# A change to a kernel

A Trainium2 kernel in raw Bass. Each change is traced through the code before it is run; then its result is given, and at the end why.

## The inputs

From the reference program:

~~~python
D_MODEL = 1024
BATCH = 1
SEQ = 512
DEPTH = 1
EPS = 1e-6
D_MIX = D_MODEL
HG_HEADS = 4
HG_DK = 128
HG_DV = 128
HG_WIDTH = HG_HEADS * HG_DV
HG_CHUNK = 64
NSA_HEADS = 8
NSA_KV_GROUPS = 2
NSA_HD = 64
NSA_WIDTH = NSA_HEADS * NSA_HD
NSA_KV = NSA_KV_GROUPS * NSA_HD
CMP_BLOCK = 32
CMP_STRIDE = 16
CMP_HIDDEN = 256
SEL_BLOCK = 64
N_SEL = 16
WINDOW = 512
Q_BLOCK = 128
ROPE_THETA = 10000.0
N_EXPERTS = 64
TOP_K = 8
N_GROUPS = 8
TOPK_GROUPS = 4
EXPERT_HIDDEN = 256
SHARED_HIDDEN = 256
ROUTED_SCALE = 2.5
EXPERT_BLOCK = 128
IN_SPLITS = (HG_WIDTH,) * 4 + (NSA_WIDTH,) + (NSA_KV,) * 6 + (3 * NSA_HEADS,)
IN_COLS = 4 * HG_WIDTH + NSA_WIDTH + 6 * NSA_KV + 3 * NSA_HEADS
DEPTH_2 = 2
HEAD_DIM = 64
N_Q_HEADS = 8
N_KV_HEADS = 2
ATTN_WIDTH = N_Q_HEADS * HEAD_DIM
KV_WIDTH = N_KV_HEADS * HEAD_DIM
LRU_HEADS = 4
LRU_WIDTH = LRU_HEADS * HEAD_DIM
CONV_GROUPS = 4
CONV_WIDTH = CONV_GROUPS * HEAD_DIM
MIX_WIDTH = ATTN_WIDTH + LRU_WIDTH + CONV_WIDTH
WINDOW_2 = 128
def setup_inputs(seed=0):
    out = dict(first_inputs(seed))
    for name, value in second_inputs(seed + 1).items():
        if name != "x":
            out[name + "_2"] = value
    return out
def setup_inputs(seed=0):
    import zlib
    import numpy as np
    out = dict(_drawn_inputs(seed))
    spreads = {}
    factors = {'norm1_g': 2.745,
     'hg_norm_g': 5.719,
     'cmp_pos_k': 8.0,
     'cmp_b1_k': 44.363,
     'cmp_b1_v': 43.662,
     'attn_sinks_2': 3.595,
     'lru_gate_a_b_2': 25.472,
     'lru_gate_x_b_2': 8.0,
     'g_final_2': 8.108,
     'cmp_pos_v': 6.705,
     'norm2_g': 3.924}
    for name, (base, spread) in spreads.items():
        noise = np.random.default_rng([zlib.crc32(name.encode()), seed]).standard_normal(out[name].shape)
        drawn = base * np.exp(spread * noise) if base else spread * noise
        out[name] = __import__('jax').numpy.asarray(drawn.astype(out[name].dtype))
    for name, factor in factors.items():
        out[name] = (out[name] * factor).astype(out[name].dtype)
    return out
~~~

## The kernel

This version passes the check below. Parts that the changes do not touch are left out, as marked.

~~~python
from contextlib import ExitStack, contextmanager
import numpy as np
import concourse.bass as bass
from concourse import mybir
F32 = mybir.dt.float32
F32R = mybir.dt.float32r
I32 = mybir.dt.int32
U32 = mybir.dt.uint32
BF16 = mybir.dt.bfloat16
ACT = mybir.ActivationFunctionType
ALU = mybir.AluOpType
AX = mybir.AxisListType
P = 128
S = 512
D = 1024
KD = D // P
TT = S // P
EPS = 1e-6
HEADS = 4
N_CMP, CMP_STRIDE, CMP_BLOCK = 31, 16, 32
E, TOPK, GROUPS, TOPG = 64, 8, 8, 4
# ... lines 22 to 25 left out
AHEAD = 6
FT = 22
NEG = -1e30
F0, Q0, KC, VC, KS, KW, VS, VW, NQ0, HI0, G0 = 0, 4, 8, 9, 10, 11, 12, 13, 14, 18, 22
IN_TILES = 26
IN_TILES_2 = 16
VEC_COLS = [
# ... lines 33 to 47 left out
VEC, NVEC = offsets(VEC_COLS)
CON, NCON = offsets(CONST_COLS)
class Chain:
    def __init__(self, eng, sem, base=0):
        self.eng, self.sem, self.base, self.n = eng, sem, base, 0
    def __call__(self, ins):
        self.n += 1
        ins.then_inc(self.sem, 1)
        self.eng.wait_ge(self.sem, self.base + self.n)
# ... lines 57 to 64 left out
    CHUNK = 1024
    def __init__(self, k, w, at, row, b, out, wk, slots=2, name=""):
        self.nc, self.w, self.at, self.row, self.b, self.out = k.nc, w, at, row, b, out
        self.slots, self.wk = slots, wk
        self.dots = k.sb(f"mod{name}_dots", [P, KD])
        self.loaded = [k.sem(f"mod{name}_loaded{s}") for s in range(slots)]
        self.summed, self.finished = k.sem(f"mod{name}_rows_summed"), k.sem(f"mod{name}_finished")
# ... lines 72 to 74 left out
    def load(self, dma, g, pieces):
        for i in pieces:
            dma.wait_ge(self.summed, KD * g + i + 1)
            dma.dma_start(self.wk[:, i % self.slots, :],
                          self.w[bass.ds(KD * g + (KD * self.at + i), 1)].rearrange("a p k -> (a p) k"))\
                .then_inc(self.loaded[i % self.slots], 16)
# ... lines 81 to 94 left out
LOG_EXP = "natural_log_exp_and_others"
# ... lines 96 to 99 left out
        self.loaded = [k.sem(f"loaded{s}") for s in range(2)]
        self.high_done, self.low_done, self.used = k.sems("high_done low_done used")
# ... lines 102 to 104 left out
    def load(self, sp, n, s, src):
        if not (isinstance(n, int) and self.base + n < 2):
            sp.wait_ge(self.low_done, n + self.base - 1)
        dst = self.raw[:, self.slot(s)]
        if len(src.shape) == 3:
            dst = dst.rearrange("p (a n) -> p a n", a=src.shape[1])
        sp.dma_start(dst, src).then_inc(self.loaded[self.slot(s)], 16)
    def split_high(self, act, r, s):
        n, q = 2 * r + s, self.slot(s)
        act.wait_ge(self.loaded[q], 16 * (r + (self.base + s) // 2 + 1))
        if not (isinstance(n, int) and self.base + n < 2):
            act.wait_ge(self.used, n + self.base - 1)
        self.nc.scalar.activation(self.high[:, q], self.raw[:, q], ACT.Copy).then_inc(self.high_done, 1)
    def split_low(self, dve, r, s):
        q = self.slot(s)
        dve.wait_ge(self.high_done, 2 * r + (s + self.base + 1))
        self.nc.vector.tensor_tensor(self.low[:, q], self.raw[:, q], self.high[:, q].bitcast(F32), ALU.subtract)\
            .then_inc(self.low_done, 1)
# ... lines 123 to 127 left out
    def ready(self, pe, r, s):
        pe.wait_ge(self.low_done, 2 * r + (s + self.base + 1))
    def part(self, s, c):
        return self.high[:, self.slot(s), c], self.low[:, self.slot(s), c]
class Root:
    def __init__(self, k, g, scale, sq, ps, made, name="root"):
        self.k, self.nc, self.g, self.scale, self.sq, self.ps, self.made = k, k.nc, g, scale, sq, ps, made
        self.squared, self.paired, self.summed, self.logged, self.rooted = (
            k.sem(f"{name}_{x}") for x in ("squared", "paired", "summed", "logged", "rooted"))
    def before(self, dve):
        if self.scale is None:
            self.nc.vector.tensor_copy(self.k.pre[:], self.g)
        else:
            self.nc.vector.scalar_tensor_tensor(out=self.k.pre[:], in0=self.scale, scalar=1.0, in1=self.g, op0=ALU.add, op1=ALU.mult)
    def square(self, act, n):
        if n == 0:
            self.nc.scalar.preload_act_table_set(LOG_EXP)
        act.wait_ge(self.made, n + 1)
        self.nc.scalar.activation(self.sq[n], self.k.xT[:, n, :], ACT.Square).then_inc(self.squared, 1)
# ... lines 147 to 156 left out
    def sum_each(self, pe):
        for n in range(KD):
            pe.wait_ge(self.squared, n + 1)
            mm = self.nc.tensor.matmul(self.ps, self.k.ones[:], self.sq[n], start=n == 0, stop=n == KD - 1)
        mm.then_inc(self.summed, 5)
    def root(self, act):
        act.wait_ge(self.summed, 5)
        self.nc.scalar.activation(self.k.rstd[:], self.ps, ACT.Ln, bias=self.k.eps[:, 0:1], scale=1.0 / D).then_inc(self.logged, 1)
        act.wait_ge(self.logged, 1)
        self.nc.scalar.activation(self.k.rstd[:], self.k.rstd[:], ACT.Exp, scale=-0.5).then_inc(self.rooted, 1)
def idle_products(k, pe, bank):
    k.nc.tensor.matmul(bank, k.ones[:], k.xT[:, 0, :], start=True, stop=True)
class Apply:
    def __init__(self, k, xn, parts, shift):
        self.k, self.nc, self.xn, self.parts, self.shift = k, k.nc, xn, parts, shift
        self.xn_ready, self.high_done, self.low_done = k.sems("xn_ready h_high h_low")
    def multiply_first(self, pe, banks, part, idle):
        idle_products(self.k, pe, idle)
        mm, (high, low) = self.nc.tensor.matmul, self.parts
# ... lines 176 to 187 left out
    def scalar(self, act):
        for n in range(KD):
            act.wait_ge(self.xn_ready, n + 1)
            self.nc.scalar.activation(self.parts[0][:, n, :], self.xn[n], ACT.Identity, bias=self.shift[:, n:n + 1])\
                .then_inc(self.high_done, 1)
# ... lines 193 to 218 left out
    def split_high(self, nc, act, r, s, j):
        act.wait_ge(self.up_in[s][j], 16 * (r + 1))
        nc.scalar.activation(self.high[:, j].rearrange("p k n -> p (k n)"), self.raw[:, s, j], ACT.Copy).then_inc(self.w_high, 1)
    def split_low(self, nc, dve, r, s, j):
        dve.wait_ge(self.w_high, 4 * r + 2 * s + j + 1)
        nc.vector.tensor_tensor(self.low[:, j].rearrange("p k n -> p (k n)"), self.raw[:, s, j],
                                self.high[:, j].rearrange("p k n -> p (k n)").bitcast(F32), ALU.subtract).then_inc(self.w_low, 1)
# ... lines 226 to 229 left out
class Tables:
# ... lines 231 to 234 left out
        self.block, self.is_here, self.of_block = k.sb("block", [P, TT, E]), k.sb("is_here", [P, TT, E], BF16), k.sb("of_block", [P, TT, 11, E], BF16)
# ... lines 236 to 239 left out
        self.ps = k.psum("table", 1)
        self.here, self.found, self.compared, self.done, self.ready = (
            k.sem(n) for n in ("here", "found", "compared", "table_done", "table_ready"))
# ... lines 243 to 279 left out
    def scale(self, n):
        return self.table[:, bass.ds(n, 1), 2:3].rearrange("p a q -> p (a q)")
class Kernel:
    def __init__(self, nc, t):
        self.nc, self.t = nc, t
        sb = nc.alloc_sbuf_tensor
        self.xT = sb("xT", [P, KD, S], F32)
        self.vec = sb("vec", [P, NVEC], F32)
        self.con = sb("con", [P, NCON], F32)
        self.ones = sb("ones", [P, P], F32)
        self.eps = sb("eps", [P, 1], F32)
        self.mod_first, self.mod_all = sb("mod", [P, 48], F32), sb("mod_all", [P, 144], F32)
        self.mod = self.mod_first
        self.pre = sb("pre", [P, KD], F32)
        self.decay = sb("decay", [P, 4], F32)
        self.lb, self.oml = sb("lb", [P, HEADS], F32), sb("oml", [P, HEADS], F32)
        self.rstd = sb("rstd", [P, S], F32)
        self.c_row = sb("c_row", [P, D], F32)
# ... lines 298 to 301 left out
    def stage(self, name):
        self.stages += 1
        self.tag = f"{name}{self.stages}_"
        with self.nc.cleanup_on_exit():
            yield
    def sem(self, name):
        return self.nc.alloc_semaphore(self.tag + name)
    def sems(self, names):
        return [self.sem(n) for n in names.split()]
    def sb(self, name, shape, dt=F32):
        return self.nc.alloc_sbuf_tensor(self.tag + name, shape, dt)
    def psum(self, name, banks):
        return self.nc.alloc_psum_tensor(self.tag + name + "_psum", [P, banks, S], F32)
    def v(self, name, a=0, b=None):
        lo, hi = VEC[name]
        return self.vec[:, lo + a:(hi if b is None else lo + b)]
# ... lines 318 to 419 stand in the diff
                self.nc.sbuf_tensor(f"h_low_{name}", [P, KD, S], F32R) as low:
            yield high, low
    def mm3(self, out, w, x, start, stop):
        mm = self.nc.tensor.matmul
        mm(out, w[0], x[0], start=start, stop=False)
        mm(out, w[0], x[1], start=False, stop=False)
        return mm(out, w[1], x[0], start=False, stop=stop)
    def feed_forward(self, layer, sub, then, beside=None, late=False):
        nc, m = self.nc, 24 * sub
        w_gu, w_dn = (self.t[f"ffn{1 + sub // 2}_{x}"][layer] for x in ("gu", "dn"))
        with nc.sbuf_tensor(f"sq_f{layer}{sub}", [P, KD, S], F32) as sq:
# ... lines 431 to 433 left out
    def second_mod(self, at, wk, slots=2, name=""):
        return Modulation(self, self.t["w_mod"], at, self.c_row[:], self.v("b_mod"), self.mod_all[:], wk, slots, name)
    def gated_layer(self, h, sq, shift, gate, w_gu, w_dn, then, beside=None, late=False):
        nc, xT, w = self.nc, self.xT, self.weights
        HALF = FT // 2
        ALL = FT + HALF
        next_g, next_scale, next_w = then
        with self.stage("ffn"):
            with nc.sbuf_tensor(self.tag + "scratch", [P, 2 * FT, S], F32) as scratch:
# ... lines 443 to 445 left out
            half = self.sb("half", [P, KD])
            ps = self.psum("ps", 8)
            norm = Apply(self, [scratch[:, n, :] for n in range(KD)], h, shift)
            rounds = 0
            if beside:
                at = CON["cos"][0]
                wk = self.con[:, at:at + 2 * Modulation.CHUNK].rearrange("p (s n) -> p s n", s=2)
                rounds, mod = beside[1], self.second_mod(beside[0], wk)
            gate_ps, silu_done, hid_done, hid_seen, hid_high_done, hid_low_done, half_done, out_done, added = self.sems(
                "gate_products silu_done hidden_done hidden_seen hidden_high_done hidden_low_done half_done out_done added")
            root = Root(self, next_g, next_scale, [sq[:, n, :] for n in range(KD)], ps[:, 0, :], added)
# ... lines 457 to 461 left out
            with nc.Block() as block:
# ... lines 463 to 570 left out
                    def split(r, s):
                        w.split_high(act, r, s)
# ... lines 573 to 598 left out
                def _(pool):
                    def hidden_high(r, s):
                        pool.wait_ge(hid_done, 2 * r + s + 3)
                        pool.sem_inc(hid_seen, 1)
                        nc.gpsimd.tensor_copy(hid_high[:, bass.ds(2 * r + s, 1), :].rearrange("p a t -> p (a t)"), sg[:, s, :])\
                            .then_inc(hid_high_done, 1)
                    in_pairs(pool, FT, hidden_high)
                @block.vector
                def _(dve):
                    dve.sem_inc(hid_done, 2)
                    def split(r, s):
                        w.split_low(dve, r, s)
                    def finish(r, s):
# ... lines 612 to 616 left out
                        part = lambda x: x[:, bass.ds(n, 1), :].rearrange("p a t -> p (a t)")
# ... lines 618 to 655 left out
                    for n in range(KD):
# ... lines 657 to 659 left out
                        nc.vector.scalar_tensor_tensor(out=xT[:, n, :], in0=ps[:, n, :], scalar=half[:, n:n + 1],
                                                       in1=xT[:, n, :], op0=ALU.mult, op1=ALU.add).then_inc(added, 1)
                    dve.sem_inc(w.used, 1)
                    if next_w:
                        w.split_both(dve, ALL + 1)
        w.base += ALL
    def first_mixer(self):
        nc, t, xT = self.nc, self.t, self.xT
        with ExitStack() as ctx:
# ... lines 669 to 678 stand in the diff
            kk, at = kk_at[:, 0:HEADS, :], kk_at[:, HEADS:, :]
            ctx.enter_context(self.stage("mix"))
            mod_rows = self.sb("mod_rows", [P, 2, Modulation.CHUNK])
            ptc, tmp = self.sb("ptc", [P, 2, TT, P]), self.sb("tmp", [P, S])
            wg, wgh, wgl = (self.sb(n, [P, KD, 24], dt) for n, dt in (("wg", F32), ("wg_high", F32R), ("wg_low", F32R)))
            w2, pos, hid = self.sb("w2", [P, 2, 2, 64]), self.sb("pos", [P, 2, 16]), self.sb("hid", [P, 2, 2, 2 * N_CMP])
# ... lines 685 to 690 stand in the diff
            items = [(qt, [(g, j) for g in range(2) for j in js], b) for qt in (3, 2, 1, 0)
# ... lines 692 to 696 left out
            flat = lambda x: x.rearrange("p n t -> p (n t)")
            q = proj[:, Q0:Q0 + HEADS, :]
# ... lines 699 to 733 left out
            (f_done, k_done, mm_done, grown, levels_out, roped, pc_zeroed, cmp_scored, cmp_masked, cmp_exp, cmp_scaled, cmp_turned,
             cmp_copied, hid_done) = self.sems(
                "f_done k_done mm_done grown levels_out roped pc_zeroed cmp_scored cmp_masked cmp_exp cmp_scaled cmp_turned cmp_copied "
                "hid_done")
            v_zeroed = self.sem("v_zeroed")
            (scores, masked, topped, expd, scaled, turned, copied, products, out_high, out_low, rooted, normed, hg_out, hg_high,
             hg_low, out_used, out_done, added) = self.sems(
                "scores masked topped expd scaled turned copied products out_high out_low rooted normed hg_out hg_high hg_low "
                "out_used out_done added")
            mod_a = Modulation(self, t["w_ada"], 2, first_row, self.v("b_ada"), self.mod_first[:], mod_rows[:], 2, "a")
            mod_b = self.second_mod(0, mod_rows[:], 2, "b")
            mod_c = self.second_mod(1, w.raw[:, (OUT + 2) % 2].rearrange("p (s n) -> p s n", s=2), 2, "c")
# ... lines 746 to 752 stand in the diff
                def _(sp):
                    def load(n):
                        if n in RAW:
                            src = t[f"w1_{RAW[n][0]}"][RAW[n][1]]
                        elif n < OUT:
                            src = t["w_in"][PIECE.index(n)]
# ... lines 759 to 770 stand in the diff
                    sp.wait_ge(evacuated, VC + 1)
                    for n in range(2):
                        for g in range(2):
                            rows = slice(64 * g, 64 * g + 64)
                            sp.dma_start(x[0:64, n, g, :], proj[rows, KC + n, 0:S - 16]).then_inc(x_loaded, 16)
                            sp.dma_start(x[64:128, n, g, :], proj[rows, KC + n, 16:S]).then_inc(x_loaded, 16)
                    for n in range(8, ALL - 2):
                        load(n)
                    sp.wait_ge(mod_c.summed, KD + mod_c.slots)
                    for n in range(ALL - 2, ALL):
# ... lines 781 to 786 stand in the diff
                    pool.wait_ge(x_loaded, 128)
                    nc.gpsimd.memset(flat(proj[:, KC:KC + 2, :]), 0.0).then_inc(pc_zeroed, 1)
                    for g in range(2, 4):
                        mod_a.load(pool, g, range(KD))
                    pool.wait_ge(mod_a.summed, 4 * KD + 2)
                    mod_b.load(pool, 0, range(KD))
                    pool.wait_ge(w.low_done, OUT + 1)
                    mod_c.load(pool, 0, range(KD))
                    pool.wait_ge(hg_out, HEADS)
                    mod_d.load(pool, 0, range(KD))
                @block.tensor
                def _(pe):
                    mm, turn_tile = nc.tensor.matmul, nc.tensor.transpose
                    ident = self.c("ident")
                    def free(name):
# ... lines 802 to 818 stand in the diff
                            m.then_inc(tile_done, 1)
                    def gate_tile():
                        pe.wait_ge(wg_low, 1)
                        pe.wait_ge(evacuated, GATES - 2)
# ... lines 823 to 825 left out
                        m.then_inc(tile_done, 1)
                    def level(i):
                        if i == 0:
                            pe.wait_ge(k_done, 1)
                            pe.wait_ge(evacuated, Q0 + 4)
# ... lines 831 to 886 left out
                    def compressed_scores():
                        pe.wait_ge(misc_free, misc["k_cmp"] + 1)
                        pe.wait_ge(evacuated, place(NQ0 + 3) + 1)
                        for qt in range(TT):
                            for g in range(2):
                                rows = slice(64 * g, 64 * g + 64)
                                for j in range(4):
                                    c = qt * P + j * 32
                                    m = mm(ps[:, 3 + g, c:c + N_CMP], proj[rows, NQ0 + j, qt * P:(qt + 1) * P], k_cmp[rows, :],
                                           start=True, stop=True)
                        m.then_inc(cmp_scored, 1)
                    def compressed_turn():
                        pe.wait_ge(cmp_scaled, 1)
                        pe.wait_ge(misc_free, misc["hid_v"] + 1)
                        for g in range(2):
                            for qt in range(TT):
# ... lines 903 to 910 stand in the diff
                    level(1)
# ... lines 912 to 1077 left out
                def _(act):
                    a = nc.scalar.activation
                    def split(n, tiles=0, outs=0):
                        act.wait_ge(w.loaded[n % 2], 16 * (n // 2 + 1))
                        if tiles:
                            act.wait_ge(tile_done, tiles)
                        if outs:
                            act.wait_ge(out_used, outs)
                        a(w.high[:, n % 2], w.raw[:, n % 2], ACT.Copy).then_inc(w.high_done, 1)
# ... lines 1087 to 1093 stand in the diff
                    def blocks_out(i):
                        m = 1 << (i - 1)
                        act.wait_ge(mm_done, i + 1)
                        for lo in range(0, P, 2 * m):
                            ins = a(at_chunks[lo:lo + m, :, lo + m:lo + 2 * m],
                                    ps[lo:lo + m, 3:7, :].rearrange("p b (c t) -> p (b c) t", t=P)[:, :, lo + m:lo + 2 * m], ACT.Copy)
                        ins.then_inc(levels_out, 1)
                    def gelu(n, name):
                        act.wait_ge(misc_done, misc[name] + 1)
                        for half, b in ((0, MISC), (1, 6)):
                            ins = a(hid[:, n, half, :], ps[:, b, 0:2 * N_CMP], ACT.Gelu_apprx_tanh,
                                    bias=self.v("b1_k" if n == 0 else "b1_v")[:, half:half + 1])
                        ins.then_inc(misc_free, 1)
                        act.wait_ge(misc_free, misc[name] + 1)
                        act.sem_inc(hid_done, 1)
# ... lines 1109 to 1124 stand in the diff
                    evacuate(6, scale=P ** -0.5)
                    evacuate(7, scale=P ** -0.5)
# ... lines 1127 to 1234 left out
                def _(dve):
                    v = nc.vector
                    chain = Chain(dve, chain_s)
                    def split(n):
                        if n - 1 in RAW:
                            dve.wait_ge(w.low_done, n)
                        dve.wait_ge(w.high_done, splits.index(n) + 1)
                        v.tensor_tensor(w.low[:, n % 2], w.raw[:, n % 2], w.high[:, n % 2].bitcast(F32), ALU.subtract)\
                            .then_inc(w.low_done, 1)
# ... lines 1244 to 1275 left out
                    def compressed_top():
# ... lines 1277 to 1285 left out
                        v.tensor_tensor(seen, seen, wide(ctop[:]), ALU.subtract).then_inc(cmp_masked, 1)
                    def compressed_scale():
                        dve.wait_ge(cmp_exp, 1)
                        chain(v.tensor_reduce(cden[:], seen, AX.X, ALU.add))
                        chain(v.reciprocal(cfac[:], cden[:]))
                        dve.wait_ge(misc_free, misc["turn_g"] + 1)
                        chain(v.tensor_tensor(cfac[:], cfac[:], gates[:, :, 0:8], ALU.mult))
# ... lines 1293 to 1300 stand in the diff
                    mod_b.free(dve)
                    mod_c.free(dve)
                    mod_d.free(dve)
# ... lines 1304 to 1310 stand in the diff
                    dve.wait_ge(f_done, HEADS)
                    v.tensor_scalar(flat(kk[:]), flat(f), -1.0, 1.0, ALU.mult, ALU.add).then_inc(k_done, 1)
# ... lines 1313 to 1321 left out
                    v.tensor_tensor(flat(q), flat(q), flat(f), ALU.mult).then_inc(grown, 1)
# ... lines 1323 to 1365 left out
                    dve.wait_ge(row_ready, 1)
# ... lines 1367 to 1372 left out
                    rope(NQ0 + 3, "rope_q3")
                    split(16)
# ... lines 1375 to 1380 stand in the diff
                        s = by_head(scores_of(i), i)
                        part = s[:, :, qt * P:(qt + 1) * P]
                        mask = self.c("causal").unsqueeze(1).broadcast_to([P, len(heads), P])
                        v.tensor_tensor(part, part, mask, ALU.add).then_inc(masked, 1)
                        dve.wait_ge(masked, i + 1)
                        v.tensor_reduce(top[:, 4 * i:4 * i + len(heads)], s, AX.X, ALU.max, negate=True).then_inc(topped, 1)
                    def scale(i):
# ... lines 1388 to 1395 left out
                    def out_to_low(qt):
                        dve.wait_ge(out_high, 4 - qt)
                        part = lambda z: z[:, 4:8, qt * P:(qt + 1) * P]
# ... lines 1399 to 1453 left out
    def second_mixer(self, layer, then):
        nc, t, xT, w = self.nc, self.t, self.xT, self.weights
        SLABS, OUTS = IN_TILES_2 // 2, KD // 2
        ALL = SLABS + OUTS
        next_g, next_scale, next_w = then
        STEPS, FIRST = 2 * TT, IN_TILES_2 - 2 * TT
# ... lines 1460 to 1510 left out
                    def first_piece():
                        w.ready(pe, 0, 0)
                        for mm in norm.multiply_first(pe, (ps[:, 0, :], ps[:, 1, :]),
                                                      lambda k, u: w.part(0, slice(k * 2 * P + u * P, k * 2 * P + (u + 1) * P)), ps[:, 2, :]):
                            mm.then_inc(tile_done, 1)
# ... lines 1516 to 1630 left out
                    def split(n):
                        if 2 <= n < SLABS + 2:
                            act.wait_ge(tile_done, 2 * n - 2)
                            act.sem_inc(w.used, 1)
                        w.split_high(act, 0, n)
# ... lines 1636 to 1718 left out
                    def split(n):
                        w.split_low(dve, 0, n)
# ... lines 1721 to 1833 left out
        nc, xT = self.nc, self.xT
# ... lines 1835 to 1839 left out
                def _(dve):
                    for n in range(KD):
                        nc.vector.scalar_tensor_tensor(out=out[:, n, :], in0=xT[:, n, :], scalar=self.pre[:, n:n + 1], in1=self.rstd[:],
                                                       op0=ALU.mult, op1=ALU.mult).then_inc(normed, 1)
                @block.sync
                def _(sp):
                    for n in range(KD):
                        sp.wait_ge(normed, n + 1)
                        sp.dma_start(self.t["out"][n * P:(n + 1) * P, :], out[:, n, :]).then_inc(stored, 16)
                    sp.wait_ge(stored, 16 * KD)
# ... lines 1850 to 1864 left out
        nc, xT, t = self.nc, self.xT, self.t
        M = TT * E
        shift = self.mod[:, 24:32]
# ... lines 1868 to 2064 left out
    def experts(self, hid, hT, wg, even, then, xg, gathered, late_expert, block_expert, used_pairs, weights, tables):
        nc, xT, t, w = self.nc, self.xT, self.t, self.weights
        gate, g = self.mod[:, 40:48], self.v("final_g")
        next_g, next_scale, next_w = then
        R, R_ALWAYS = NBLK // 2, E // 2
        FIRST = R_ALWAYS - AHEAD // 2
        H = KD // 2
        with self.stage("experts"):
            raw = weights.raw
            high, low = weights.high, weights.low
            with nc.sbuf_tensor(self.tag + "acc", [P, TT, D], F32) as acc:
# ... lines 2076 to 2091 left out
            gain, eps2 = self.sb("gain", [P, KD]), self.sb("eps2", [P, 1])
# ... lines 2093 to 2368 left out
                    def split(r, s, j):
                        n = 2 * r + s
                        if isinstance(n, int) and n == 0:
                            return
                        act.wait_ge(gu_done, 2 * n + j - 1)
                        weights.split_high(nc, act, r, s, j)
# ... lines 2375 to 2407 left out
                    def root(i, src, at):
                        act.wait_ge(totals, i + 1)
                        r = self.rstd[:, at]
                        a(r, src, ACT.Ln, bias=eps2[:, 0:1], scale=1.0 / D).then_inc(logged, 1)
                        act.wait_ge(logged, i + 1)
                        a(r, r, ACT.Exp, scale=-0.5)
# ... lines 2414 to 2456 left out
                    def split(r, s, j):
                        weights.split_low(nc, dve, r, s, j)
# ... lines 2459 to 2599 left out
    hq, hf, hi, hgt, nq, kc, vc, ks, vs, kw, vw, ng = (w[:, at[n]:at[n + 1]] for n in range(12))
    fm = np.concatenate([hf, hq, kc, vc, ks, kw, vs, vw, nq[:, PAIRED], hi, hgt], axis=1)
    by_row = lambda w: np.ascontiguousarray(w.T).reshape(-1, P, D)
    a = {"xT": np.ascontiguousarray(i["x"][0].T), "w_ada": by_row(i["w_ada"][0]), "w_in": pair_groups(fm),
         "c_row": np.ascontiguousarray(np.broadcast_to(i["c"], (P, D))), "c_row_2": np.ascontiguousarray(np.broadcast_to(i["c_2"], (P, D))),
         "w_gates": np.ascontiguousarray(ng.reshape(KD, P, 8, 3).transpose(1, 0, 3, 2).reshape(P, KD, 24))}
# ... lines 2606 to 2635 left out
    vecs = {
        "b_ada": i["b_ada"][0], "norm1_g": i["norm1_g"][0], "lb0": i["hg_lb_logits"][0],
        "lb1": i["hg_lb_logits"][1], "hg_norm_g": i["hg_norm_g"][0], "b1_k": i["cmp_b1_k"][0], "b1_v": i["cmp_b1_v"][0],
        "norm2_g": i["norm2_g"][0], "final_g": i["final_g"], "b_mod": i["b_mod_2"], "g_norm": i["g_norm_2"], "conv_w": i["lru_conv_w_2"], "conv_b": i["lru_conv_b_2"],
        "gate_a_b": i["lru_gate_a_b_2"], "gate_x_b": i["lru_gate_x_b_2"], "lam": i["lru_lambda_2"],
        "sc_conv_w": i["sc_conv_w_2"], "g_final": i["g_final_2"],
# ... lines 2642 to 2658 left out
        k.weights = Weights(k)
# ... lines 2660 to 2686 left out
~~~

## The check

Each version is built for the chip and then run in the instruction-level simulator with its race detector on. The run must end, and the outputs must be finite and agree with the reference within bounds. A version can fail by a data race, a semaphore race, a deadlock, NaN or inf, wrong values, a read of memory that it has not written, or a refusal by the build. The simulator fills memory that was never written with NaN and refuses most reads of bytes that still belong to an earlier tile. The race detector takes semaphore waits and drains, with what follows from them, as order. Queue order serves between TensorE's matmuls and transposes, except in the row-tile case below; on another engine it does not order a compute instruction's write after an earlier compute instruction's read, whatever the distance. It also counts as data races, when nothing orders them, two engines on one PSUM bank and 32-partition quadrant, reads included; two matmuls from different row tiles of one tiling mode into one bank and quadrant; and two Pool instructions in which different Q7 cores both read or both write the same 16 partitions, the cores being counted from each operand's start partition. A wait on an engine's compute instruction covers its earlier compute instructions. Most reads of SBUF or PSUM bytes last written under another tensor's name are refused, padding included.

## Change 1, to the kernel above

~~~diff
--- before.py
+++ after.py
@@ -318,102 +318,6 @@
     def c(self, name):
         lo, hi = CON[name]
         return self.con[:, lo:hi]
-    def start(self, next_w, first_row, second_row, row_ready):
-        nc, t, w = self.nc, self.t, self.weights
-        SLOTS, CH = 4, Modulation.CHUNK
-        with self.stage("start"):
-            wk, dots = self.sb("wk", [P, SLOTS, 2, CH]), self.sb("dots", [P, 2 * KD])
-            sq, ps = self.sb("sq", [P, KD, S]), self.psum("ps", 2)
-            e, s2, z, pos = (self.sb(x, [P, 4]) for x in "e s2 z pos".split())
-            loaded, halves = [self.sem(f"loaded{s}") for s in range(SLOTS)], [self.sem(f"half{n}") for n in range(2 * SLOTS)]
-            (vec_loaded, row_loaded, x_loaded, ones_done, there, c_ready, abs_done, lb_sub, lb_done, chain_s, summed) = self.sems(
-                "vec_loaded row_loaded x_loaded ones_done there c_ready abs_done lb_sub lb_done chain summed")
-            root = Root(self, self.v("norm1_g"), self.mod[:, 8:16], [sq[:, n, :] for n in range(KD)], ps[:, 1, :], there)
-            with nc.Block() as block:
-                @block.sync
-                def _(sp):
-                    sp.dma_start(first_row, t["c_row"]).then_inc(row_loaded, 16)
-                    sp.dma_start(self.vec[:], t["vecs"]).then_inc(vec_loaded, 16)
-                    for k in range(SLOTS):
-                        sp.dma_start(wk[:, k], t["w_ada"][k:KD + k + 1:KD].rearrange("a p n -> p a n")).then_inc(loaded[k], 16)
-                    w.load(sp, 0, 0, next_w[0])
-                    sp.dma_start(self.xT[:], t["xT"].rearrange("(n p) t -> p n t", p=P)).then_inc(x_loaded, 16)
-                    for g in range(2):
-                        for k in range(SLOTS, KD):
-                            if g == 0:
-                                sp.wait_ge(summed, 2 * (k - SLOTS) + 2)
-                            sp.dma_start(wk[:, k - SLOTS, g, :], t["w_ada"][KD * g + k]).then_inc(halves[SLOTS * g + k - SLOTS], 16)
-                    w.load(sp, 1, 1, next_w[1])
-                    sp.dma_start(self.c_row[:], t["c_row_2"]).then_inc(second_row, 16)
-                @block.gpsimd
-                def _(pool):
-                    nc.gpsimd.memset(self.eps[:], EPS).then_inc(ones_done, 1)
-                    nc.gpsimd.memset(self.ones[:], 1.0).then_inc(ones_done, 1)
-                @block.scalar
-                def _(act):
-                    act.wait_ge(row_loaded, 16)
-                    nc.scalar.activation(first_row, first_row, ACT.Silu).then_inc(c_ready, 1)
-                    act.wait_ge(vec_loaded, 16)
-                    nc.scalar.activation(e[:], self.v("lam"), ACT.Abs).then_inc(abs_done, 1)
-                    act.wait_ge(abs_done, 1)
-                    nc.scalar.activation(e[:], e[:], ACT.Exp, scale=-1.0).then_inc(abs_done, 1)
-                    act.wait_ge(lb_sub, 1)
-                    nc.scalar.activation(self.lb[:], self.lb[:], ACT.Sigmoid).then_inc(lb_done, 1)
-                    w.split_high(act, 0, 0)
-                    act.wait_ge(x_loaded, 16)
-                    act.sem_inc(there, KD)
-                    for n in range(KD):
-                        root.square(act, n)
-                    act.wait_ge(ones_done, 2)
-                    root.root(act)
-                    act.wait_ge(second_row, 16)
-                    nc.scalar.activation(self.c_row[:], self.c_row[:], ACT.Silu).then_inc(row_ready, 1)
-                @block.vector
-                def _(dve):
-                    chain, v, poly = Chain(dve, chain_s), nc.vector, self.decay
-                    dve.wait_ge(vec_loaded, 16)
-                    v.tensor_tensor(self.lb[:], self.v("lb0"), self.v("lb1"), ALU.subtract).then_inc(lb_sub, 1)
-                    dve.wait_ge(abs_done, 2)
-                    chain(v.tensor_scalar(z[:], e[:], 2.0, None, ALU.add))
-                    chain(v.reciprocal(z[:], z[:]))
-                    chain(v.tensor_tensor(z[:], z[:], e[:], ALU.mult))
-                    chain(v.tensor_tensor(s2[:], z[:], z[:], ALU.mult))
-                    chain(v.tensor_scalar(poly[:], s2[:], 2.0 / 17, 2.0 / 15, ALU.mult, ALU.add))
-                    for n in (13, 11, 9, 7, 5, 3, 1):
-                        chain(v.tensor_tensor(poly[:], poly[:], s2[:], ALU.mult))
-                        chain(v.tensor_scalar(poly[:], poly[:], 2.0 / n, None, ALU.add))
-                    chain(v.tensor_tensor(poly[:], poly[:], z[:], ALU.mult))
-                    chain(v.tensor_scalar(pos[:], self.v("lam"), -1.0, 0.0, ALU.mult, ALU.max))
-                    chain(v.tensor_tensor(poly[:], poly[:], pos[:], ALU.add))
-                    v.tensor_scalar(poly[:], poly[:], -8.0, None, ALU.mult)
-                    dve.wait_ge(lb_done, 1)
-                    v.tensor_scalar(self.oml[:], self.lb[:], -1.0, 1.0, ALU.mult, ALU.add)
-                    dve.wait_ge(c_ready, 1)
-                    def rows(k, g):
-                        x = wk[:, k % SLOTS, g, :]
-                        n = KD * g + k
-                        v.scalar_tensor_tensor(out=x, in0=x, scalar=1.0, in1=first_row, op0=ALU.mult, op1=ALU.mult,
-                                               accum_out=dots[:, n:n + 1]).then_inc(summed, 1)
-                    for k in range(SLOTS):
-                        dve.wait_ge(loaded[k], 16)
-                        for g in range(2):
-                            rows(k, g)
-                    w.split_low(dve, 0, 0)
-                    for g in range(2):
-                        for k in range(SLOTS, KD):
-                            dve.wait_ge(halves[SLOTS * g + k - SLOTS], 16)
-                            rows(k, g)
-                    dve.wait_ge(summed, 2 * KD)
-                    chain(v.tensor_tensor(self.mod[:, 0:16], dots[:], self.v("b_ada", 0, 16), ALU.add))
-                    root.before(dve)
-                @block.tensor
-                def _(pe):
-                    pe.wait_ge(ones_done, 2)
-                    pe.wait_ge(vec_loaded, 16)
-                    pe.wait_ge(loaded[SLOTS - 1], 16)
-                    for _ in range(4):
-                        nc.tensor.matmul(ps[:, 0, 0:NVEC], self.ones[:], self.vec[:], start=True, stop=True)
-                    root.sum_each(pe)
     @contextmanager
     def parts(self, name):
         with self.nc.sbuf_tensor(f"h_high_{name}", [P, KD, S], F32R) as high, \
@@ -669,10 +573,10 @@
             ctx.enter_context(self.stage("pieces"))
             w = self.weights = Weights(self)
             first_row = self.sb("first_row", [P, D])[:]
-            second_row, row_ready = self.sems("second_row row_ready")
-            self.start([t["w_in"][n].rearrange("p k n -> p (k n)") for n in range(2)], first_row, second_row, row_ready)
             tile = lambda name, shape, dt=F32: ctx.enter_context(nc.sbuf_tensor(name, shape, dt))
             with nc.sbuf_tensor("first_high", [P, KD, S], F32R) as hh, nc.sbuf_tensor("first_low", [P, KD, S], F32R) as hl:
+                pass
+            with nc.sbuf_tensor("first_xs", [P, KD, S], F32), nc.sbuf_tensor("first_squares", [P, KD, S], F32) as sq:
                 pass
             h = ctx.enter_context(self.parts("1"))
             proj, kk_at = tile("proj", [P, IN_TILES, S]), tile("kk_at", [P, 2 * HEADS, S])
@@ -685,6 +589,8 @@
             gates, k_cmp, v_cmp = self.sb("gates", [P, TT, 24]), self.sb("k_cmp", [P, N_CMP]), self.sb("v_cmp", [P, 4, P])
             ctop, cden, cfac = (self.sb(n, [P, TT, 8]) for n in ("ctop", "cden", "cfac"))
             dec = self.sb("dec", [P, HEADS * TT])
+            dots, gain = self.sb("dots", [P, 2 * KD]), self.sb("gain", [P, KD])
+            lam_e, lam_s, lam_z, lam_pos = (self.sb(x, [P, 4]) for x in "lam_e lam_s lam_z lam_pos".split())
             ps = self.psum("ps", 8)
             MISC = 7
             bank = lambda b: ps[:, b, :]
@@ -746,7 +652,17 @@
             mod_d = self.second_mod(2, kk_at[:].rearrange("p (s a) n -> p s (a n)", a=2), 4, "d")
             FIRST_BESIDE = 6
             RECURRENT = (11, 13, 15, 16)
-            norm = Apply(self, [proj[:, n, :] for n in range(IN_TILES - KD, IN_TILES)], h, self.mod[:, 0:8])
+            FIRST = 4
+            ROWS = 7
+            row_slots = [flat(proj[:, FIRST + 2 * j:FIRST + 2 * j + 2, :]) for j in range(ROWS)]
+            first_w = kk_at[:].rearrange("p (a m) t -> p a (m t)", a=2).rearrange("p a (k n) -> p a k n", k=KD)
+            hn = [proj[:, n, :] for n in range(IN_TILES - KD, IN_TILES)]
+            first_bank = lambda at_: bank(at_ if at_ < FIRST else at_ % 3)
+            row_in, x_in, first_w_in = ([self.sem(f"{name}{j}") for j in range(n)] for name, n in (("row_in", ROWS), ("x_in", 2), ("first_w_in", 2)))
+            (vec_loaded, c_loaded, ones_done, c_ready, lam_done, lb_sub, lb_done, row_summed, squared, square_sums, first_logged, first_rooted,
+             xn_made, h_made, h_high, h_low, second_row, row_ready) = self.sems(
+                "vec_loaded c_loaded ones_done c_ready lam_done lb_sub lb_done row_summed squared square_sums first_logged first_rooted "
+                "xn_made h_made h_high h_low second_row row_ready")
             root = Root(self, self.v("norm2_g"), self.mod[:, 32:40], [proj[:, n, :] for n in range(NQ0, NQ0 + 8)], bank(out_bank[0]), added)
             with nc.Block() as block:
                 @block.sync
@@ -759,12 +675,37 @@
                         else:
                             src = t["w_out"][n - OUT]
                         w.load(sp, n, n, src.rearrange("p k n -> p (k n)"))
+                    def ada(i):
+                        k, shift = i // 2, i % 2
+                        if i >= ROWS:
+                            sp.wait_ge(row_summed, i - ROWS + 1)
+                        sp.dma_start(row_slots[i % ROWS], t["w_ada"][k if shift else KD + k]).then_inc(row_in[i % ROWS], 16)
+                    def first_weights(half):
+                        ks = slice(4 * half, 4 * half + 4)
+                        for a in range(2):
+                            sp.dma_start(first_w[:, a, ks, :], t["w_in"][a][:, ks, :]).then_inc(first_w_in[half], 16)
+                    sp.dma_start(first_row, t["c_row"]).then_inc(c_loaded, 16)
+                    sp.dma_start(self.vec[:], t["vecs"]).then_inc(vec_loaded, 16)
+                    for i in range(2):
+                        ada(i)
+                    for half in range(2):
+                        sp.dma_start(xT[:, 4 * half:4 * half + 4, :],
+                                     t["xT"][4 * P * half:4 * P * (half + 1)].rearrange("(n p) t -> p n t", p=P)).then_inc(x_in[half], 16)
+                    first_weights(0)
+                    for i in range(2, 12):
+                        ada(i)
+                    first_weights(1)
+                    for i in range(12, 2 * KD):
+                        ada(i)
+                    for n in range(2):
+                        sp.sem_inc(w.loaded[n], 16)
+                    load(2)
                     sp.dma_start(wg[:], t["w_gates"]).then_inc(small_loaded, 16)
                     for n, name in enumerate("kv"):
                         sp.dma_start(w2[:, n], t[f"w2_{name}"]).then_inc(small_loaded, 16)
                         sp.dma_start(pos[:, n], t[f"pos_{name}"]).then_inc(small_loaded, 16)
-                    for n in range(2, 4):
-                        load(n)
+                    load(3)
+                    sp.dma_start(self.c_row[:], t["c_row_2"]).then_inc(second_row, 16)
                     sp.dma_start(self.con[:], t["consts"]).then_inc(con_loaded, 16)
                     for n in range(4, 8):
                         load(n)
@@ -781,6 +722,8 @@
                         load(n)
                 @block.gpsimd
                 def _(pool):
+                    nc.gpsimd.memset(self.eps[:], EPS).then_inc(ones_done, 1)
+                    nc.gpsimd.memset(self.ones[:], 1.0).then_inc(ones_done, 1)
                     for g in range(2):
                         mod_a.load(pool, g, range(KD))
                     nc.gpsimd.memset(v_cmp[:], 0.0).then_inc(v_zeroed, 1)
@@ -802,17 +745,31 @@
                         if misc[name]:
                             pe.wait_ge(misc_free, misc[name])
                         return bank(MISC)
-                    def first_piece():
-                        w.ready(pe, 0, 0)
-                        for m in norm.multiply_first(pe, (bank(0), bank(1)),
-                                                     lambda k, u: w.part(0, slice(k * 2 * P + u * P, k * 2 * P + (u + 1) * P)), bank(2)):
-                            m.then_inc(tile_done, 1)
+                    def first_tiles():
+                        pe.wait_ge(ones_done, 2)
+                        pe.wait_ge(vec_loaded, 16)
+                        for _ in range(4):
+                            mm(bank(6)[:, 0:NVEC], self.ones[:], self.vec[:], start=True, stop=True)
+                        for n in range(KD):
+                            pe.wait_ge(squared, n + 1)
+                            m = mm(bank(MISC), self.ones[:], sq[:, n, :], start=n == 0, stop=n == KD - 1)
+                        m.then_inc(square_sums, 1)
+                        idle_products(self, pe, bank(6))
+                        for k in range(KD):
+                            if k % 4 == 0:
+                                pe.wait_ge(first_w_in[k // 4], 32)
+                            pe.wait_ge(h_made, k + 1)
+                            for i in range(FIRST):
+                                m = mm(bank(i), first_w[:, i // 2, k, (i % 2) * P:(i % 2 + 1) * P], hn[k], start=k == 0, stop=k == KD - 1)
+                                if k == KD - 1:
+                                    m.then_inc(tile_done, 1)
                     def project(i, ks=range(KD)):
                         n, u, at_ = PIECE[i // 2], i % 2, place(i)
                         w.ready(pe, 0, n)
-                        if at_ >= 3:
-                            pe.wait_ge(evacuated, at_ - 2)
+                        pe.wait_ge(evacuated, at_ - 2)
                         for k in ks:
+                            if i == FIRST:
+                                pe.wait_ge(h_low, k + 1)
                             c = slice(k * 2 * P + u * P, k * 2 * P + (u + 1) * P)
                             m = self.mm3(bank(at_ % 3), w.part(n, c), (h[0][:, k, :], h[1][:, k, :]), start=k == 0, stop=k == KD - 1)
                         if KD - 1 in ks:
@@ -903,8 +860,8 @@
                                 m = turn_tile(ps[:, 5 + g, qt * P:(qt + 1) * P], pc[:, qt, 4 * g:4 * g + 4, :].rearrange("p h k -> p (h k)"),
                                               ident)
                         m.then_inc(cmp_turned, 1)
-                    first_piece()
-                    for i in range(2, 9):
+                    first_tiles()
+                    for i in range(FIRST, 9):
                         project(i)
                     level(0)
                     project(9)
@@ -1087,7 +1044,7 @@
                     def evacuate(i, func=ACT.Copy, scale=1.0):
                         at_ = place(i)
                         act.wait_ge(tile_done, at_ + 1)
-                        a(proj[:, i, :], bank(at_ % 3), func, scale=scale).then_inc(evacuated, 1)
+                        a(proj[:, i, :], first_bank(at_), func, scale=scale).then_inc(evacuated, 1)
                     def turned_tile(tile, name):
                         act.wait_ge(misc_done, misc[name] + 1)
                         a(proj[:, tile, :], bank(MISC), ACT.Copy).then_inc(misc_free, 1)
@@ -1109,16 +1066,43 @@
                     def copy_misc(out, name, cols):
                         act.wait_ge(misc_done, misc[name] + 1)
                         a(out, bank(MISC)[:, 0:cols], ACT.Copy).then_inc(misc_free, 1)
-                    norm.scalar(act)
-                    w.split_high(act, 0, 1)
+                    act.sem_inc(w.high_done, 2)
+                    act.wait_ge(c_loaded, 16)
+                    a(first_row, first_row, ACT.Silu).then_inc(c_ready, 1)
+                    act.wait_ge(vec_loaded, 16)
+                    a(lam_e[:], self.v("lam"), ACT.Abs).then_inc(lam_done, 1)
+                    act.wait_ge(lam_done, 1)
+                    a(lam_e[:], lam_e[:], ACT.Exp, scale=-1.0).then_inc(lam_done, 1)
+                    act.wait_ge(lb_sub, 1)
+                    a(self.lb[:], self.lb[:], ACT.Sigmoid).then_inc(lb_done, 1)
+                    nc.scalar.preload_act_table_set(LOG_EXP)
+                    for n in range(KD):
+                        if n % 4 == 0:
+                            act.wait_ge(x_in[n // 4], 16)
+                        a(sq[:, n, :], xT[:, n, :], ACT.Square).then_inc(squared, 1)
+                    act.wait_ge(square_sums, 1)
+                    act.wait_ge(ones_done, 1)
+                    a(self.rstd[:], bank(MISC), ACT.Ln, bias=self.eps[:, 0:1], scale=1.0 / D).then_inc(first_logged, 1)
+                    act.wait_ge(first_logged, 1)
+                    a(self.rstd[:], self.rstd[:], ACT.Exp, scale=-0.5).then_inc(first_rooted, 1)
+                    for n in range(KD):
+                        act.wait_ge(xn_made, n + 1)
+                        a(hn[n], hn[n], ACT.Identity, bias=self.mod[:, n:n + 1]).then_inc(h_made, 1)
+                        if n:
+                            act.wait_ge(h_made, n)
+                            a(h[0][:, n - 1, :], hn[n - 1], ACT.Copy).then_inc(h_high, 1)
+                    act.wait_ge(h_made, KD)
+                    a(h[0][:, KD - 1, :], hn[KD - 1], ACT.Copy).then_inc(h_high, 1)
+                    split(2)
                     act.wait_ge(small_loaded, 80)
                     a(wgh[:], wg[:], ACT.Copy).then_inc(wg_high, 1)
                     evacuate(0, ACT.Sigmoid)
                     evacuate(1, ACT.Sigmoid)
-                    split(2, 2)
                     evacuate(2, ACT.Sigmoid)
                     evacuate(3, ACT.Sigmoid)
-                    split(3, 4)
+                    split(3)
+                    act.wait_ge(second_row, 16)
+                    a(self.c_row[:], self.c_row[:], ACT.Silu).then_inc(row_ready, 1)
                     evacuate(4, scale=P ** -0.5)
                     evacuate(5, scale=P ** -0.5)
                     split(4, 6)
@@ -1293,8 +1277,38 @@
                         keep = self.c("cmp_keep").unsqueeze(1).broadcast_to([P, 8, N_CMP])
                         chain(v.tensor_tensor(seen[:, 0], seen[:, 0], keep, ALU.mult))
                         v.tensor_tensor(seen, seen, wide(cfac[:]), ALU.mult).then_inc(cmp_scaled, 1)
-                    norm.vector(dve)
-                    w.split_low(dve, 0, 1)
+                    def modulate(k):
+                        dve.wait_ge(row_summed, 2 * k + 2)
+                        v.scalar_tensor_tensor(out=self.pre[:, k:k + 1], in0=dots[:, 2 * k:2 * k + 1], scalar=self.v("norm1_g", k, k + 1),
+                                               in1=gain[:, k:k + 1], op0=ALU.mult, op1=ALU.add)
+                        chain(v.tensor_tensor(self.mod[:, k:k + 1], dots[:, 2 * k + 1:2 * k + 2], self.v("b_ada", k, k + 1), ALU.add))
+                        if k == 0:
+                            dve.wait_ge(first_rooted, 1)
+                        v.scalar_tensor_tensor(out=hn[k], in0=xT[:, k, :], scalar=self.pre[:, k:k + 1], in1=self.rstd[:],
+                                               op0=ALU.mult, op1=ALU.mult).then_inc(xn_made, 1)
+                    def low_h(n):
+                        dve.wait_ge(h_high, n + 1)
+                        v.tensor_tensor(h[1][:, n, :], hn[n], h[0][:, n, :].bitcast(F32), ALU.subtract).then_inc(h_low, 1)
+                    dve.sem_inc(w.low_done, 2)
+                    dve.wait_ge(vec_loaded, 16)
+                    v.tensor_tensor(self.lb[:], self.v("lb0"), self.v("lb1"), ALU.subtract).then_inc(lb_sub, 1)
+                    chain(v.scalar_tensor_tensor(out=gain[:], in0=self.v("b_ada", KD, 2 * KD), scalar=1.0, in1=self.v("norm1_g"),
+                                                 op0=ALU.add, op1=ALU.mult))
+                    dve.wait_ge(c_ready, 1)
+                    for i in range(2 * KD):
+                        dve.wait_ge(row_in[i % ROWS], 16 * (i // ROWS + 1))
+                        x_row = row_slots[i % ROWS]
+                        v.scalar_tensor_tensor(out=x_row, in0=x_row, scalar=1.0, in1=first_row, op0=ALU.mult, op1=ALU.mult,
+                                               accum_out=dots[:, i:i + 1]).then_inc(row_summed, 1)
+                        if i % 2:
+                            modulate(i // 2)
+                    dve.wait_ge(lb_done, 1)
+                    v.tensor_scalar(self.oml[:], self.lb[:], -1.0, 1.0, ALU.mult, ALU.add)
+                    for n in range(3):
+                        low_h(n)
+                    split(2)
+                    for n in range(3, KD):
+                        low_h(n)
                     dve.wait_ge(wg_high, 1)
                     v.tensor_tensor(wgl[:], wg[:], wgh[:].bitcast(F32), ALU.subtract).then_inc(wg_low, 1)
                     mod_a.free(dve)
@@ -1304,7 +1318,6 @@
                     forget(0)
                     forget(1)
                     mod_a.multiply(dve, 0, range(0, 2))
-                    split(2)
                     forget(2)
                     mod_a.multiply(dve, 0, range(2, 3))
                     forget(3)
@@ -1375,6 +1388,19 @@
                     mod_b.multiply(dve, 0, range(5, 7))
                     split(17)
                     mod_b.multiply(dve, 0, range(7, 8))
+                    dve.wait_ge(lam_done, 2)
+                    chain(v.tensor_scalar(lam_z[:], lam_e[:], 2.0, None, ALU.add))
+                    chain(v.reciprocal(lam_z[:], lam_z[:]))
+                    chain(v.tensor_tensor(lam_z[:], lam_z[:], lam_e[:], ALU.mult))
+                    chain(v.tensor_tensor(lam_s[:], lam_z[:], lam_z[:], ALU.mult))
+                    chain(v.tensor_scalar(self.decay[:], lam_s[:], 2.0 / 17, 2.0 / 15, ALU.mult, ALU.add))
+                    for n in (13, 11, 9, 7, 5, 3, 1):
+                        chain(v.tensor_tensor(self.decay[:], self.decay[:], lam_s[:], ALU.mult))
+                        chain(v.tensor_scalar(self.decay[:], self.decay[:], 2.0 / n, None, ALU.add))
+                    chain(v.tensor_tensor(self.decay[:], self.decay[:], lam_z[:], ALU.mult))
+                    chain(v.tensor_scalar(lam_pos[:], self.v("lam"), -1.0, 0.0, ALU.mult, ALU.max))
+                    chain(v.tensor_tensor(self.decay[:], self.decay[:], lam_pos[:], ALU.add))
+                    v.tensor_scalar(self.decay[:], self.decay[:], -8.0, None, ALU.mult)
                     def find_top(i):
                         qt, heads, _ = items[i]
                         dve.wait_ge(scores, i + 1)
~~~

### Trace

1. Hunks in order.
   - `start` is removed, with its block, its buffers (`wk`, `sq`, `ps`) and its semaphores.
   - The call goes. `first_xs` and `first_squares` are opened and closed before `h`, and `sq` is kept.
   - `dots`, `gain` and four `lam_*` tiles are added.
   - `norm` goes. `row_slots`, `first_w`, `hn`, `first_bank` and new semaphores arrive.
   - SP loads rows, xT and weights in halves, adds 16 to each `w.loaded`, then runs `load(2)` and `load(3)`.
   - Pool sets `eps` and `ones`.
   - PE gets `first_tiles` for four tiles, and `project` starts at 4.
   - `evacuate` uses `first_bank`.
   - ACT and DVE get the start work; the `decay` polynomial moves late.

2. Bytes of `row_slots`: j = 0..6 gives `proj` tiles 4..17, 1024 floats each. `hn` is tiles 18..25, so they are disjoint. `first_w` is 2*8*256 = 4096 floats, exactly `kk_at` (8*512). All are written by DMA or DVE under their own names before any read.

3. Row ring. Rows 0..6 load with no wait. Row 7 waits `row_summed >= 1`, which is row 0 done in slot 0; row 14 waits 8, which is row 7 done; row 15 waits 9. DVE waits `row_in[i % ROWS]` at 16, 32, 48. Slot 0 sees rows 0, 7, 14, never two in flight, so no wait can be met by another row's engines.

4. Does `sq` lie over something live? `first_xs` and `first_squares` have the shapes and order of `h_high_1` and `h_low_1`, so `sq` should share bytes with `h[1]`. ACT writes `sq`, PE reads it and posts `square_sums`, ACT posts `first_rooted`, and DVE waits for that in `modulate(0)`, before any `low_h`. Every `h[1]` write follows the last `sq` read, and each `h[1]` chunk is read only after `pe.wait_ge(h_low, k + 1)`.

5. PSUM. Sums go to bank 7 and idle products to bank 6. ACT's Ln reads bank 7 while PE writes bank 6, a different bank. PE then waits `h_made`, which follows the Ln, before any later use of bank 7. First tiles use banks 0..3. Tile 4 goes to bank 1 and waits `evacuated >= 2`, so tile 1 is out. Tile 5 goes to bank 2 and waits 3. Tile 6 goes to bank 0 and waits 4. Bank 3 is next used by `level(0)`, which waits `k_done` and `evacuated`. The four open groups lie in four banks, so one group's `first_mm` clears nothing of another's, as the Trainium skill's PSUM page states the zero region.

6. Weight counters. `w.loaded[0]` is 16 by SP's `sem_inc`, then 32 after `load(2)`; `split(2)` waits 16*(2//2+1) = 32. `w.loaded[1]` likewise serves `split(3)`. The DMA page of the Trainium skill advises a semaphore at 0 at first DMA use; here SP raises it before issuing the DMA, and only both increments together reach 32. `high_done` starts at 2, replacing the two former splits, and `low_done` starts at 2. `load(2)` waits 1, `load(3)` waits 2, `load(4)` waits 3, and `project(4)` waits 3. The `splits` list is in left-out lines; the number of earlier increments is unchanged. The high and low slots of pieces 0 and 1 are no longer read, so dropping the tile waits of `split(2, 2)` and `split(3, 4)` leaves no reader uncovered. `split(4, 6)` waits for tiles 4 and 5, the readers of piece 2.

7. Normalisation. `modulate(k)` waits `row_summed >= 2k+2`. `pre[k]` is followed by the chained `mod[k]`, and that wait covers both. xT is ordered because ACT waited both `x_in` before `first_rooted`. ACT waits `xn_made`, adds `mod[:, n]` in place, then waits `h_made >= n` before copying chunk n-1; the last copy waits 8. `low_h(n)` waits `h_high`. Row order: even i holds w_ada[KD+k] (scale) in `dots[2k]`, odd i holds shift. `pre = dots*g + (b+1)*g` equals (scale+1)*g. The values agree.

8. Overwrites. Tile 4 is evacuated after `tile_done >= 5`, which needs all `h_low`, hence all rows done. Later evacuations into 18..25 also follow `h_low`, so ACT's own earlier reads of `hn` are covered through DVE and PE. `kk` is written after `f_done >= HEADS`; `forget` stands in left-out lines, but it transforms tiles the last of which ACT evacuates after PE has finished `first_w`.

9. Cycle? ACT needs `lb_sub`, which DVE posts right after `vec_loaded`. DVE stops at `modulate(0)` for `first_rooted`. That needs PE's sums, which need xT, which SP issues before row 7. `load(2)` needs row 9 summed; PE's first tiles need no split. ACT's `second_row` wait needs only `load(3)` and earlier. No loop closes.

10. Removed waits. In `start`, the `oml` write was followed by waits on later row sums and by the block end. Now `v.tensor_scalar(self.oml[:], ...)` carries no increment, and `forget(0)` presumably reads it. Is there a wait on a later DVE instruction in between? `low_h` waits on ACT, `split(2)` waits `high_done`, and `wg_high` is ACT's. None visibly covers `oml`. Eight `low_h`, one split and the `wgl` subtract lie between. The Trainium skill's VectorE page says one intervening DVE op removes the stale read, and the stated check rules out queue order at any distance only for a write after a read. The reader's lines are left out, so this stays a residual risk.

11. The late `decay` chain. `lam_done >= 2` covers `lam_e`; every step but the last is chained, and the last write is unread in this stage's printed lines. `self.lb` is finished by ACT before `lb_done`. `row_ready` is now posted by ACT before evacuation 4, and DVE's wait is much later. `mod[:, 8:16]` loses its writer; its only printed reader was the removed root.

12. Names and space. The semaphore names `h_high` and `h_low` clash with nothing once `Apply` is gone here. Added SBUF is about 160 bytes before padding, while `start`'s buffers vanish. The fp32 matmul operands share a dtype, and N = 512 fits one bank.

13. Weighing: the riskiest new access is `sq` over `h[1]`, closed by `dve.wait_ge(first_rooted, 1)`. The uncovered `oml` read is the main doubt, as a data race. No certain fault was found; the forecast is a pass.

Verdict before the run: it passes the check (chance of passing: 68 in 100).

### Result

The version failed with a data race.

~~~text
RaceCondition: Single-core race (core 0)
READ(oml) without proper synchronization with prior op WRITE(oml) which is DVE instruction #43, but this READ is only synchronized with DVE instructions through #42.
Prior Instruction I-2610 : DVE TensorScalarPtr wait:S[mix2_lb_done]>=1 out=[dt.float32@oml_set:[[4, 128], [1, 4]]] in=[dt.float32@lb_set:[[4, 128], [1, 4]], -1, 1] op0=AluOpType.mult reverse0=False op1=AluOpType.add reverse1=False apply_transpose=False is_tensor_scalar_addr=False is_scalar_tensor_tensor=False is_tensor_tensor_scan=False negate_second_output=False 
Current Instruction I-2640 : DVE TensorScalarPtr wait:S[mix2_evacuated]>=1 out=[dt.float32@proj_set:[[13312, 128], [1, 512]]] in=[dt.float32@proj_set:[[13312, 128], [1, 512]], dt.float32@oml_set:[[4, 128], [1, 1]], dt.float32@lb_set:[[4, 128], [1, 1]]] op0=AluOpType.mult reverse0=False op1=AluOpType.add reverse1=False apply_transpose=False is_tensor_scalar_addr=False is_scalar_tensor_tensor=False is_tensor_tensor_scan=False negate_second_output=False  update:S[mix2_f_done]++1
~~~

## Trying a fix

Step 10 found it: I-2610 (DVE #43) is the `self.oml` write waiting `lb_done`, and I-2640, likely in `forget(0)`, reads `oml` synchronized only through #42. A repair must make DVE wait for #43; `chain` supplies this at the write, for every later reader.

~~~diff
--- before.py
+++ after.py
@@ -1304,5 +1304,5 @@
                             modulate(i // 2)
                     dve.wait_ge(lb_done, 1)
-                    v.tensor_scalar(self.oml[:], self.lb[:], -1.0, 1.0, ALU.mult, ALU.add)
+                    chain(v.tensor_scalar(self.oml[:], self.lb[:], -1.0, 1.0, ALU.mult, ALU.add))
                     for n in range(3):
                         low_h(n)
~~~

The write now increments `chain_s`, and DVE waits for that count before any `low_h` or `forget`, so #43 is complete before I-2640 issues. The wait depends only on the instruction just issued and closes no cycle. The other printed early DVE results are chained or signalled. Remaining risk: a second hidden race through left-out lines, such as the rest of `forget`, writers of `kk_at`, or a fixed count on `chain_s`. Chance of passing: 80 in 100.

The patched version passed the check.

The run confirms that waiting for the `oml` write clears the race and that no other fault shows in the check; the patched version was not run on a chip. The patch cures the fault for the check, holding `low_h(0)` until `oml` is written. Moving the `lb_done` wait and write before the row sums is another place, since later waits on `row_summed` would then cover the write (not run). "chained or signalled" misses the bare `self.pre` write, which the chained `self.mod` write covers. Placing the read in `forget(0)` was a guess.

## Why change 1 failed

The check takes only waits and drains as order for a DVE read after a DVE write. In `start`, row sums with `then_inc(summed, 1)` followed the bare write, and `dve.wait_ge(summed, 2 * KD)` covered it. The Trainium skill's VectorE page measured stale reads between consecutive operations, gone with one in between; here eight `low_h`, `split(2)` and the `wgl` subtract intervene, so no harm follows (not run).

On a chip. Only the checker objects to this; by the code and the pages no harm to the result on a chip follows (not run).

The trace in hindsight. Step 10 failed in its weighing. It found the right line, listed the waits after it and wrote "None visibly covers `oml`", then let the doubt go on two grounds. It used the page's "one intervening DVE op" remark, a measurement on silicon, as if it bound the race detector. It also drew comfort from the check's sentence about a write after a read, which grants nothing to a read after a write. Between compute instructions of one engine, the check takes "semaphore waits and drains" as order and grants queue order only to TensorE's matmuls and transposes, except in the row-tile case.

The row sums and `modulate` calls, whose increments later waits reach, now all stand before the write. The same step noted that `start` had waits on later row sums, and their loss should have decided the forecast.

Step 9 is loose: `ada(15)` waits `row_summed` at 9, which is row 8 in the numbering of step 3, not row 9. Its conclusion stands. The bare final `decay` write of step 11 is unchanged in the patched version.

To carry over. When a change moves an unsignalled DVE write behind the increments whose later wait used to cover it, find a wait that reaches that write or a later DVE compute instruction, or an explicit DVE drain, before its first DVE reader. Intervening DVE operations do not count as order for this race detector.
